# A change to a kernel

A Trainium2 kernel in raw Bass. Each change is traced through the code before it is run; then its result is given, and at the end why.

## The inputs

From the reference program:

~~~python
D_MODEL = 1024
BATCH = 1
SEQ = 512
DEPTH = 1
DEC_BATCH = 8
DEC_SEQ = 4
PAST_LEN = 4096
PAGE_SIZE = 128
N_META = 16
MIX_WIDTH = D_MODEL
GDN_WIDTH = MIX_WIDTH // 2
CONF_WIDTH = MIX_WIDTH - GDN_WIDTH
GDN_HEAD_DIM = 128
GDN_HEADS = GDN_WIDTH // GDN_HEAD_DIM
GDN_CONV = 4
GDN_CHUNK = 64
QKV_WIDTH = 3 * GDN_WIDTH
CONF_CONV = 31
IN_WIDTH = QKV_WIDTH + GDN_WIDTH + 2 * GDN_HEADS + 2 * CONF_WIDTH
N_KEYS = 128
N_EXPERTS = N_KEYS * N_KEYS
PEER_HEADS = 8
PEER_KEY_DIM = 128
PEER_TOPK = 16
PEER_BLOCK = 128
DT_MIN = 0.001
DT_MAX = 0.1
EPS = 1e-6
kernel_name = 'gdn_conformer_peer_hybrid_step'
_drawn_inputs = setup_inputs
def setup_inputs(seed: int = 0) -> dict:
    key = jax.random.key(seed)
    ks = jax.random.split(key, 24)
    f32 = jnp.float32
    def nrm(k, shape, scale):
        return scale * jax.random.normal(k, shape, f32)
    dt = jnp.exp(jax.random.uniform(ks[7], (DEPTH, GDN_HEADS), f32, math.log(DT_MIN), math.log(DT_MAX)))
    return {
        'x_prompt': nrm(ks[0], (BATCH, SEQ, D_MODEL), 1.0),
        'x_sample': nrm(ks[1], (DEC_BATCH, DEC_SEQ, D_MODEL), 1.0),
        'state_gdn': nrm(ks[2], (DEPTH, DEC_BATCH, GDN_HEADS, GDN_HEAD_DIM, GDN_HEAD_DIM), 0.05),
        'state_qkv_conv': nrm(ks[3], (DEPTH, DEC_BATCH, GDN_CONV - 1, QKV_WIDTH), 1.0),
        'state_conf_conv': nrm(ks[4], (DEPTH, DEC_BATCH, CONF_CONV - 1, CONF_WIDTH), 1.0),
        'meta_tokens': nrm(ks[5], (N_META, D_MODEL), 1.0),
        'norm_mix_w': 1.0 + nrm(ks[6], (DEPTH, D_MODEL), 0.02),
        'w_in': nrm(ks[8], (DEPTH, D_MODEL, IN_WIDTH), D_MODEL ** -0.5),
        'conv_qkv_w': nrm(ks[9], (DEPTH, GDN_CONV, QKV_WIDTH), GDN_CONV ** -0.5),
        'a_log': jnp.log(jax.random.uniform(ks[10], (DEPTH, GDN_HEADS), f32, 1.0, 16.0)),
        'dt_bias': dt + jnp.log(-jnp.expm1(-dt)),
        'gdn_norm_w': 1.0 + nrm(ks[11], (DEPTH, GDN_HEAD_DIM), 0.02),
        'conf_dw_w': nrm(ks[12], (DEPTH, CONF_CONV, CONF_WIDTH), CONF_CONV ** -0.5),
        'conf_dw_b': nrm(ks[13], (DEPTH, CONF_WIDTH), 0.02),
        'conf_ln_w': 1.0 + nrm(ks[14], (DEPTH, CONF_WIDTH), 0.02),
        'conf_ln_b': nrm(ks[15], (DEPTH, CONF_WIDTH), 0.02),
        'w_out': nrm(ks[16], (DEPTH, MIX_WIDTH, D_MODEL), MIX_WIDTH ** -0.5),
        'norm_ffn_w': 1.0 + nrm(ks[17], (DEPTH, D_MODEL), 0.02),
        'w_query': nrm(ks[18], (DEPTH, D_MODEL, PEER_HEADS * 2 * PEER_KEY_DIM), D_MODEL ** -0.5),
        'sub_keys': nrm(ks[19], (DEPTH, PEER_HEADS, 2, N_KEYS, PEER_KEY_DIM), PEER_KEY_DIM ** -0.5),
        'expert_u': nrm(ks[20], (DEPTH, N_EXPERTS, D_MODEL), D_MODEL ** -0.5),
        'expert_v': nrm(ks[21], (DEPTH, N_EXPERTS, D_MODEL), PEER_HEADS ** -0.5),
        'final_norm_w': 1.0 + nrm(ks[22], (D_MODEL,), 0.02),
    }
def setup_inputs(seed=0):
    import zlib
    import numpy as np
    out = dict(_drawn_inputs(seed))
    spreads = {}
    factors = {'gdn_norm_w': 36.311,
     'conf_ln_w': 29.482,
     'conf_ln_b': 30.477,
     'final_norm_w': 22.467,
     'norm_ffn_w': 16.386}
    for name, (base, spread) in spreads.items():
        noise = np.random.default_rng([zlib.crc32(name.encode()), seed]).standard_normal(out[name].shape)
        drawn = base * np.exp(spread * noise) if base else spread * noise
        out[name] = jnp.asarray(drawn.astype(out[name].dtype))
    for name, factor in factors.items():
        out[name] = (out[name] * factor).astype(out[name].dtype)
    return out
~~~

## The kernel

This version passes the check below. Parts that the changes do not touch are left out, as marked.

~~~python
from contextlib import ExitStack
import numpy as np
import concourse.bass as bass
from concourse import mybir
# ... lines 5 to 10 stand in the diff
P = 128
D = 1024
KT = D // P
META, SEQ, NSEQ, STEPS = 16, 512, 8, 4
TP = META + SEQ
TS = NSEQ * STEPS
NT = TP + TS
TB = 112
NTB = NT // TB
HALF = NT // 2
HEADS, DH = 4, 128
# ... lines 22 to 27 left out
CEXT = (CC - 1) + TP
CSEG = (CC - 1) + STEPS
PH, KD, NK, TOPK = 8, 128, 128, 16
NE = NK * NK
# ... lines 32 to 36 left out
SAMPLE = len(CHUNKS) - 1
WB = 256
GE = 2
NGRP = NK // GE
GB = 56
NGB = NT // GB
NG1, TURN2 = 18, 6
NGA = NG1 + TURN2 * (NGB // 2)
ISG = 4
NGF = NGRP - NGA
assert NT == NTB * TB and NT == NGB * GB and NG1 % 2 == 0 and TURN2 % 2 == 0 and NGF % 2 == 0
class Steps:
    def __init__(self, sem, counts):
        self.sem, self.counts, self.n = sem, counts, 0
    def op(self, ins, *name):
        ins.then_inc(self.sem, 1)
# ... lines 53 to 55 left out
        return ins
    def now(self, eng):
        if self.n:
            eng.wait_ge(self.sem, self.n)
    def wait(self, eng, *name):
        eng.wait_ge(self.sem, self.counts.get(name, 1))
def linear_blocks():
# ... lines 63 to 70 left out
    blocks += [("out", i, [("out", WB * i, WB)]) for i in range(D // WB)]
    blocks += [("query", i, [("query", WB * i, WB)]) for i in range(2 * PH * KD // WB)]
    return blocks
BLOCKS = linear_blocks()
GLUS = [b for b, x in enumerate(BLOCKS) if x[0] == "glu"]
UNIT0 = [0]
for _kind, _, _parts in BLOCKS:
    UNIT0.append(UNIT0[-1] + (NTB if _kind == "out" else 2 * sum(n for _, _, n in _parts) // P))
# ... lines 79 to 85 stand in the diff
               "query": w_query[0].rearrange("(k p) n -> p k n", p=P)}
    h2_dram = nc.dram_tensor("h2_dram", (NT, D), F32, kind="Internal").ap()
    gate_dram = nc.dram_tensor("gate_dram", (NGB, NK, NK, GB), F32, kind="Internal").ap()
    act_dram = nc.dram_tensor("act_dram", (GE * NGA, P, NT), F32, kind="Internal").ap()
    ctx = ExitStack()
    with ctx:
        def at(name, shape, dt, word):
            return nc.alloc_sbuf_tensor_at(name, shape, dt, offset=base + 4 * word)
        base = -(-nc.sbuf_base // 64) * 64
# ... lines 95 to 101 stand in the diff
            assert used[region] <= room
            return t
        ident = place("ident", [P, P])
        tri = place("tri", [P, P])
# ... lines 106 to 114 left out
        iota = place("iota", [P, P])
        cols = place("cols", [P, 61])
        dwcols = place("dwcols", [P, CC * NG])
        w_wrow = used["all"]
        wrow = place("wrow", [TB, D])
        w_xT = used["all"]
        xT = place("xT", [P, 2, KT, NT], F32R)
        WR = place("WR", [P, 2, 2, KT, WB], F32R)
        RAW = place("RAW", [P, 4, KT, WB])
        late = used["all"]
        raws = late - 4 * KT * WB
        used["x"] = used["m"] = used["t"] = used["g"] = used["e"] = used["n"] = late
        h = place("h", [TB, NTB, D], region="n")
        xn = place("xn", [TB, 2, D], region="n")
        sq = place("sq", [TB, D], region="n")
# ... lines 130 to 143 left out
        ctmp = place("ctmp", [P, NT], region="m")
# ... lines 145 to 150 left out
        gdn0 = used["m"]
        used["c"] = gdn0
# ... lines 153 to 157 left out
        used["d"] = gdn0
        used["d1"] = w_xT
        def delta_set(i, region):
            B = {}
            for name, shape in (("KH", [P, HEADS, DH]), ("KHT", [P, HEADS, P]), ("KE", [P, HEADS, DH]),
                                ("RA", [P, HEADS, 2, DH]), ("RB", [P, HEADS, 2, DH])):
                B[name] = place(f"{name}_{i}", shape, region=region)
            B["M"] = [place(f"M{m}_{i}", [P, HEADS, P], region=region) for m in range(8)]
            B["AT"] = place(f"AT_{i}", [P, HEADS, P], region=region)
            B["VN"] = place(f"VN_{i}", [P, HEADS, DH], region=region)
            return B
        SETS = [delta_set(0, "d"), delta_set(1, "d1")]
# ... lines 170 to 178 stand in the diff
        qT = place("qT", [P, 2, NT], region="t")
        keysT = place("keysT", [P, 2 * PH, NK], region="t")
        scores = place("scores", [TB, NTB, 2 * PH, NK], region="t")
        best = place("best", [TB, 2 * PH, TOPK], region="t")
# ... lines 183 to 186 left out
        topi = place("topi", [TB, PAIRS], U32, region="t")
        topa = place("topa", [TB, 2, PAIRS], U32, region="t")
        topf = place("topf", [TB, 2, PAIRS], region="t")
        pick = place("pick", [TB, NTB, 3, PAIRS], region="t")
# ... lines 191 to 198 stand in the diff
        CN = at("CN", [TB, NTB, CW], F32, m0)
        lnst = at("lnst", [TB, NTB, 6 + 2 + 2], F32, late + 1088)
        sqb = [at(f"sqb{i}", [P, NT], F32, m0 + 512 + 1024 * i) for i in range(2)]
        RA2 = at("RA2", [P, 3 * CW], F32, raws)
        KTM = at("KTM", [TS, NSEQ * DH], F32, w_xT + 512 * 3)
        assert SAMPLE % 2 == 1
        RA3 = at("RA3", [CC - 1 + TS, CW], F32, late + 1176 + 832)
        ONB = [at(f"ONB{i}", [P, HEADS, DH], F32, m0 - 2048 + 512 * i) for i in range(2)]
        mixf = [at(f"mixf{i}", [P, HEADS, P], F32, m0 - 1024 + 512 * i) for i in range(2)]
        keysrow = at("keysrow", [P, 2 * PH, KD], F32, used["n"])
# ... lines 209 to 215 stand in the diff
        VR1 = at("VR1", [P, 2, GE, D], F32R, wrs + 4 * KT * P)
        VR0 = at("VR0", [P, 2, GE, D], F32R, wrs)
        AR = place("AR", [P, 2, 2, GE, NT], F32R, region="e")
        Gt = place("Gt", [P, 2, NGB, GE * GB], region="e")
        actv = place("actv", [P, 2, NT], region="e")
        prod = place("prod", [P, 2, NT], region="e")
        yT = place("yT", [P, KT, NT], region="e")
        hf = place("hf", [TB, NTB, D], region="e")
        yo = place("yo", [TB, 2, D], region="e")
        fs = place("fs", [TB, 24], region="e")
        bank = [ctx.enter_context(nc.psum_tensor(f"bank{i}", [P, 512], F32)) for i in range(8)]
        def sem(name):
            return ctx.enter_context(nc.semaphore(name))
        V = Steps(sem("vector_done"), counts.setdefault("V", {}))
        A = Steps(sem("scalar_done"), counts.setdefault("A", {}))
        T = Steps(sem("tensor_done"), counts.setdefault("T", {}))
        G = Steps(sem("gpsimd_done"), counts.setdefault("G", {}))
        h_in = [sem(f"h_in{i}") for i in range(2)]
        row_in = [sem(f"row_in{i}") for i in range(3)]
        small_in = sem("small_in")
        raw_in = [sem(f"raw_in{i}") for i in range(4)]
# ... lines 237 to 248 stand in the diff
        a_high, a_low = sem("a_high"), sem("a_low")
        v_high, v_low = sem("v_high"), sem("v_low")
        y_mm, y_add = sem("y_mm"), sem("y_add")
        hf_in = sem("hf_in")
        y_out = [sem(f"y_out{i}") for i in range(2)]
        out_done = sem("out_done")
        h2_done = sem("h2_done")
        ss_in = [sem(f"ss_in{i}") for i in range(HEADS)]
        nb = len(BLOCKS)
        first = {k: next(b for b in range(nb) if BLOCKS[b][0] == k) for k in ("ab", "out", "query")}
        raw_count = []
        for b in range(nb):
# ... lines 261 to 307 left out
        def grant(eng, s_, n):
            eng.sem_inc(s_, n)
        class Grp:
            def __init__(self, k, turn=None, step=2):
                self.k, self.turn, self.step = k, turn, step
            def __add__(self, n):
                return Grp(self.k + n, self.turn, self.step)
            def __rmul__(self, m):
                return m * self.k if self.turn is None else self.turn * (self.step * m) + m * self.k
        def gate_slots(k, h):
            at_, halves = 2 * GE * k + h, 2 * GE * TURN2
            return range(GB // 2 * at_ // halves, GB // 2 * (at_ + 1) // halves)
        def par(g):
            return g.k % 2
        def half_of(g):
            return g.k // 2 if g.turn is None else g.turn * (g.step // 2) + g.k // 2
        def vbuf(q):
            return VR0 if q.k >= NGF and par(q) == 0 else VR1
        def unit_read(eng, u):
            b = max(b for b in range(nb) if UNIT0[b] <= u)
            (V if BLOCKS[b][0] == "out" else A).wait(eng, "unit", u)
# ... lines 329 to 342 left out
        def _(sp):
# ... lines 344 to 353 left out
            def load_row(w, s):
                sp.dma_start(wrow[:], w.to_broadcast([TB, D])).then_inc(s, 16)
            load_rows(h, h_in[0])
            load_row(norm_mix_w, row_in[0])
            def mixer_io():
                sp.dma_start(conf_sample[0][:, 0:CC - 1 - STEPS, :], state_conf[0][:, STEPS:CC - 1, :]
                             ).then_inc(out_done, 16)
                for hh in range(HEADS):
                    V.wait(sp, "low", first["out"] + hh // 2)
# ... lines 363 to 379 left out
            for b in range(nb):
                if b == first["out"] + 2:
# ... lines 382 to 387 left out
                    sp.dma_start(keysrow[:], sub_keys[0].rearrange("h p k d -> k (h p) d")).then_inc(h_in[1], 16)
                    load_row(norm_ffn_w, row_in[1])
                if b >= 4:
                    V.wait(sp, "low", b - 4)
# ... lines 392 to 394 left out
                                 ).then_inc(raw_in[b % 4], 16)
                    at_ += n
                if b == first["query"] + 5:
                    V.wait(sp, "h2", "last")
# ... lines 399 to 418 stand in the diff
                V.wait(sp, "low", nb - 4 + (g - nb) % 4)
                load_u(Grp(g))
            with sp.Fori(0, NG1 // 2, 1) as i:
                for k in range(2):
                    next_u(Grp(k + 2, i))
                    store_act(Grp(k, i))
            with sp.Fori(0, NGB // 2, 1) as i:
                for blk in range(2):
                    for k in range(TURN2 // 2 * blk, TURN2 // 2 * (blk + 1)):
                        next_u(Grp(NG1 + k + 2, i, TURN2))
                        store_act(Grp(NG1 + k, i, TURN2))
                    sp.wait_ge(gate_bank, i * (GB // 2) + ((blk + 1) * (GB // 4) + 4))
                    sp.dma_start(gate_dram[bass.ds(i * 2 + blk, 1)].rearrange("a p k n -> (a p) k n"),
                                 gblk[:, blk]).then_inc(gblk_out[blk], 16)
            def load_v(q, g):
                load(Vraw[:, par(q)], lambda k: Vw[:, k, :], g, v_in[par(q)])
# ... lines 435 to 441 stand in the diff
                sp.wait_ge(gblk_out[blk], 16 * (NGB // 2 + 1))
            for q in range(2):
                load_g(Grp(q), Grp(NGA + q))
            sp.dma_start(hf[:], h2_dram.rearrange("(t p) d -> p t d", p=TB)).then_inc(hf_in, 16)
            with sp.Fori(0, NGF // 2 - 1, 1) as i:
                for k in range(2):
                    q = Grp(k + 2, i)
                    next_u(q + NGA)
                    sp.wait_ge(a_mul, GE * (q + -1) + 2)
                    load_g(q, q + NGA)
                    sp.wait_ge(v_low, 1 * (q + -1))
# ... lines 453 to 459 stand in the diff
                    q = g + NGF
                    sp.wait_ge(a_mul, GE * (q + -1) + 2)
                    load(actC[:, k], lambda k_: act_dram[k_].rearrange("k p n -> p k n"), g, act_in[k])
                    load_g(q, g)
# ... lines 464 to 479 left out
        def _(pool):
# ... lines 481 to 528 left out
            op(pool.iota(iota[:], pattern=[[1, P]], base=0, channel_multiplier=0,
# ... lines 530 to 537 left out
            for c in range(NG - 1):
                if c == 2:
                    V.wait(pool, "low", first["out"] - 2)
                    op(pool.memset(gext[2][:, 0:CC - 1], 0.0))
                V.wait(pool, "glu", c)
                for j in range(CC):
                    w = dwcols[:, NG * j + c:NG * j + c + 1]
                    parts = conv_parts(cT[:, c, 0:TP], cT[:, c, TP:], gext[c][:, 0:CEXT], gext[c][:, CEXT:], j)
                    tmp = ctmp[:, 0:TP], ctmp[:, TP:].rearrange("p (q s) -> p q s", q=NSEQ)
                    for (d, x), t_ in zip(parts, tmp):
                        if j == 0:
                            G.op(pool.tensor_scalar(d, x, w, cols[:, 48 + c:49 + c], ALU.mult, ALU.add))
                        else:
                            G.op(pool.tensor_scalar(t_, x, w, None, ALU.mult))
                    G.now(pool)
                    if j:
                        for (d, x), t_ in zip(parts, tmp):
# ... lines 555 to 582 stand in the diff
            G.wait(pe, "ident")
            pe.wait_ge(small_in, 160)
            pe.transpose(bank[4][:, 0:61], crow[:], ident[0:61, 0:61])
            T.op(pe.transpose(bank[4][:, 128:128 + CC * NG], dwrow[:], ident[0:CC * NG, 0:CC * NG]), "cols")
            for c in range(NQ):
                last = pe.transpose(bank[5][:, 24 * c:24 * c + 24], sqkv[:, P * c:P * c + P], ident[0:24, 0:24])
            T.op(last, "sqT")
            for c in range(NG):
                for r in range(2):
                    last = pe.transpose(bank[6 + c // 2][:, 240 * (c % 2) + 120 * r:240 * (c % 2) + 120 * r + 120],
                                        sconf[:, r, P * c:P * c + P], ident[0:120, 0:120])
            T.op(last, "scT")
            def norm(k):
                for t in range(NTB):
                    V.wait(pe, "xn", k, t)
                    for i in range(2):
                        if t >= 2:
                            V.wait(pe, "xlow", k, t - 2, i)
                        for j in range(4):
                            last = pe.transpose(bank[2 * (t % 2) + i][:, j * TB:(j + 1) * TB],
                                                xn[:, t % 2, (4 * i + j) * P:(4 * i + j + 1) * P],
                                                ident[0:TB, 0:TB])
                        T.op(last, "xT", k, t, i)
            def linear(b):
                kind, _, parts = BLOCKS[b]
                V.wait(pe, "low", b)
                W = WR[:, b % 2]
                for u in range(UNIT0[b], UNIT0[b + 1]):
# ... lines 611 to 613 left out
                    for kt in range(KT):
                        for i, (pw, px) in enumerate(((0, 0), (0, 1), (1, 0))):
# ... lines 616 to 619 left out
                            else:
                                m, half = n // 2, n % 2
# ... lines 622 to 624 left out
            def scalars(b):
# ... lines 626 to 631 left out
                elif b == SC_CUM:
                    V.wait(pe, "g")
                    V.wait(pe, "gm")
                    for ci, (c0, c) in enumerate(CHUNKS):
                        s_ = ci == SAMPLE
# ... lines 637 to 664 left out
            def tile(ci):
                c0, c = CHUNKS[ci]
                s_ = ci == SAMPLE
# ... lines 668 to 815 left out
            for t in range(NTB):
# ... lines 817 to 821 left out
                for c in range(NG):
                    last = pe.transpose(bank[4 + t % 2][:, c * TB:(c + 1) * TB], CN[:, t, c * P:(c + 1) * P],
                                        ident[0:TB, 0:TB])
# ... lines 825 to 829 left out
            unit_read(pe, UNIT0[first["query"]] - 1)
            pe.wait_ge(h_in[1], 96)
            for i in range(4):
                for j in range(4):
                    last = pe.transpose(bank[4 + i][:, j * P:(j + 1) * P], keysrow[:, 4 * i + j, :], ident[:])
# ... lines 835 to 837 left out
            def score(ct):
                unit_read(pe, UNIT0[first["query"]] + 2 * ct + 1)
# ... lines 840 to 843 left out
                for t in range(NTB):
                    last = mm(bank[4 + 2 * (ct % 2) + t // 4][0:TB, (t % 4) * P:(t % 4) * P + P],
                              qT[:, ct % 2, t * TB:(t + 1) * TB], keysT[:, ct, :])
                T.op(last, "score", ct)
            for b in range(first["query"], nb):
                linear(b)
# ... lines 850 to 890 stand in the diff
                if t >= 2:
                    V.wait(pe, "pairT", t - 2)
                for i in range(3):
                    last = pe.transpose(bank[4 + t % 2][:, i * TB:(i + 1) * TB], pick[:, t, i, :], ident[0:TB, 0:TB])
# ... lines 895 to 911 stand in the diff
                pe.wait_ge(a_low, GE * q + GE)
                pe.wait_ge(v_low, 1 * q + 1)
                for u in range(2 * KT):
                    dt, half = u // 2, u % 2
                    if q.k < NGF:
                        bk = bank[4 + u % 4]
                        pe.wait_ge(y_add, 2 * KT * q + (u + 1))
                    else:
                        bk = bank[u % 8]
                        pe.wait_ge(y_add, 2 * KT * q + (u - 3))
                    for j in range(GE):
                        for i, (pw, pa) in enumerate(((0, 0), (0, 1), (1, 0))):
                            last = mm(bk[:, 0:HALF], VR[:, pw, j, dt * P:(dt + 1) * P],
                                      AR[:, par(q), pa, j, half * HALF:(half + 1) * HALF],
# ... lines 926 to 940 stand in the diff
            V.wait(pe, "y_all")
            for t in range(NTB):
                for i in range(2):
                    if t >= 2:
                        V.wait(pe, "hf", t - 2, i)
                    for j in range(4):
                        last = pe.transpose(bank[2 * (t % 2) + i][0:TB, j * P:(j + 1) * P],
                                            yT[:, 4 * i + j, t * TB:(t + 1) * TB], ident[:])
                    T.op(last, "y", t, i)
        @block.scalar
        def _(act):
            def fn(out, in_, f, *name, **kw):
                return A.op(act.activation(out, in_, f, **kw), *name)
            def high(b):
                n = sum(x[2] for x in BLOCKS[b][2])
                act.wait_ge(raw_in[b % 4], 16 * raw_count[b])
                if b >= 2:
                    T.wait(act, "unit", UNIT0[b - 1] - 1)
                fn(WR[:, b % 2, 0, :, 0:n], RAW[:, b % 4, :, 0:n], ACT.Copy, "high", b)
# ... lines 960 to 976 left out
            def evacuate(b):
                kind, i, _ = BLOCKS[b]
                for u in range(UNIT0[b], UNIT0[b + 1]):
                    n = u - UNIT0[b]
                    m, half = n // 2, n % 2
# ... lines 982 to 984 left out
                    T.wait(act, "unit", u)
# ... lines 986 to 1010 left out
                    elif kind == "glu":
                        if n == 0 and i == 1:
                            V.wait(act, "xn", 1, NTB - 1)
                        if n == 0 and i >= 2:
                            V.wait(act, "low", first["out"] - 2)
# ... lines 1016 to 1073 left out
            V.wait(act, "low", first["out"] - 1)
            for i in range(3):
                fn(RA2[0:QC - 1 + TS, 512 * i:512 * i + 512], bank[4 + i][0:QC - 1 + TS, :], ACT.Copy, "tails")
            def tile(ci):
                c0, c = CHUNKS[ci]
                s_ = ci == SAMPLE
# ... lines 1080 to 1133 left out
            for t in range(NTB):
# ... lines 1135 to 1139 left out
                mixed(("chigh", t), mixf[t % 2][:, :, 0:TB], xT[:, 0, HEADS:KT, t * TB:(t + 1) * TB])
# ... lines 1141 to 1145 left out
            for i in range(4):
                T.wait(act, "keys") if i == 0 else None
                fn(keysT[:, 4 * i:4 * i + 4, :], bank[4 + i][:, :].rearrange("p (k n) -> p k n", k=4), ACT.Copy,
                   "keys")
            for b in range(first["query"], nb):
                evacuate(b)
                if b + 2 < nb:
                    high(b + 2)
                for ct in (2 * (b - first["query"]), 2 * (b - first["query"]) + 1):
                    T.wait(act, "score", ct)
                    fn(scores[:, 0:4, ct, :], bank[4 + 2 * (ct % 2)][0:TB, :].rearrange("p (t n) -> p t n", t=4),
                       ACT.Copy)
                    fn(scores[:, 4, ct, :], bank[5 + 2 * (ct % 2)][0:TB, 0:P], ACT.Copy, "score", ct)
# ... lines 1159 to 1198 stand in the diff
                if j == 0:
                    act.wait_ge(y_mm, 2 * KT * q)
                act.activation(AR[:, par(q), 0, j, :], prod[:, j, :], ACT.Copy).then_inc(a_high, 1)
            def split_v(q):
# ... lines 1203 to 1212 stand in the diff
                blk, q = n // (GB // 4), n % (GB // 4)
                act.wait_ge(gate_mm, i * (GB // 2) + (n + 1 + ISG))
                if q == 0:
                    act.wait_ge(gblk_out[blk], i * 16 + 16)
                act.activation(gblk[:, blk, :, 4 * q:4 * q + 4],
                               bank[4 + n % 4][:, :].rearrange("p (k n) -> p n k", k=4), ACT.Copy
# ... lines 1219 to 1225 stand in the diff
                act.wait_ge(act_out[i], 16 * (NGA + 1))
            first_part(Grp(NGA))
            with act.Fori(0, NGF // 2 - 1, 1) as i:
                for k in range(2):
                    split_v(Grp(k, i))
                    first_part(Grp(k + 1 + NGA, i))
            split_v(Grp(NGF - 2))
            first_part(Grp(NGRP - 1), True)
            split_v(Grp(NGF - 1))
            with act.Fori(0, NGA // 2, 1) as i:
                for k in range(2):
                    q = Grp(NGF + k, i)
# ... lines 1238 to 1247 left out
        def _(dve):
            def op(ins, *name):
                return V.op(ins, *name)
            def chain(ins, *name):
                V.op(ins, *name)
                V.now(dve)
            tt = dve.tensor_tensor
            def low(b):
# ... lines 1256 to 1261 left out
            def norm(k):
# ... lines 1263 to 1267 left out
                def lows(t):
                    for i in range(2):
                        A.wait(dve, "xhigh", k, t, i)
                        o_ = (slice(None), slice(4 * i, 4 * i + 4), slice(t * TB, (t + 1) * TB))
# ... lines 1272 to 1322 left out
            for b in range(first["out"]):
                kind, i, _ = BLOCKS[b]
                if kind == "qkv":
                    for c in (2 * i, 2 * i + 1):
                        e = c % 2
                        A.wait(dve, "unit", UNIT0[b] + 2 * (c % 2) + 1)
# ... lines 1329 to 1340 left out
                elif kind == "glu":
# ... lines 1342 to 1344 left out
                    A.wait(dve, "unit", UNIT0[b] + 3)
# ... lines 1346 to 1370 left out
            def tile(ci):
                c0, c = CHUNKS[ci]
                s_ = ci == SAMPLE
# ... lines 1374 to 1519 left out
            for t in range(NTB):
                A.wait(dve, "chigh", t)
                o_ = (slice(None), slice(HEADS, KT), slice(t * TB, (t + 1) * TB))
# ... lines 1523 to 1525 left out
            for b in range(first["out"], first["query"]):
# ... lines 1527 to 1529 left out
                for t in range(NTB):
                    T.wait(dve, "unit", UNIT0[b] + t)
# ... lines 1532 to 1539 left out
            for t in range(NTB):
# ... lines 1541 to 1570 left out
                op(tt(hr, hr, gmax[:].unsqueeze(2).to_broadcast([TB, PH, TOPK]), ALU.subtract), "top", t)
# ... lines 1572 to 1574 left out
                for x in range(2):
                    chain(tt(eqa[:], iota[0:TB, 0:TOPK].unsqueeze(1).to_broadcast([TB, PAIRS, TOPK]),
                             topf[:, x, :].unsqueeze(2).to_broadcast([TB, PAIRS, TOPK]), ALU.is_equal))
                    chain(tt(sel[:].rearrange("p (h r) a -> p h r a", h=PH),
                             eqa[:].rearrange("p (h r) a -> p h r a", h=PH),
                             fv[:, :, x, :].unsqueeze(2).to_broadcast(sh), ALU.mult))
# ... lines 1581 to 1583 left out
            chain(dve.tensor_reduce(gsum[:], gv, AX.X, ALU.add))
            chain(dve.reciprocal(gsum[:], gsum[:]))
            op(tt(gv, gv, gsum[:].unsqueeze(3).to_broadcast([TB, NTB, PH, TOPK]), ALU.mult), "gates")
            for t in range(NTB):
# ... lines 1588 to 1595 stand in the diff
                    dve.wait_ge(gate_mm, i * (GB // 2) + (n + 1))
# ... lines 1597 to 1613 stand in the diff
                tt(prod[:, j, :].rearrange("p (b n) -> p b n", b=NGB), src.rearrange("p (b n) -> p b n", b=NGB),
                   Gt[:, par(q), :, j * GB:(j + 1) * GB], ALU.mult).then_inc(a_mul, 1)
            def low_a(q, j):
# ... lines 1617 to 1629 stand in the diff
                dve.wait_ge(act_in[par(q)], 16 * (half_of(q) + (1 - NGF // 2)))
                for j in range(GE):
                    gated(q, j, actC[:, par(q), j, :])
                for j in range(GE):
                    low_a(q, j)
            def sums(q):
                for u in range(2 * KT):
                    dt, half = u // 2, u % 2
                    y = yT[:, dt, half * HALF:(half + 1) * HALF]
                    dve.wait_ge(y_mm, 2 * KT * q + (2 * KT + u + 1))
                    tt(y, y, bank[4 + u % 4 if q.k < NGF else u % 8][:, 0:HALF], ALU.add).then_inc(y_add, 1)
            grant(dve, a_mul, 2)
            grant(dve, y_add, 4)
            dve.wait_ge(gblk_out[0], 16 * (NGB // 2 + 1))
            dve.wait_ge(gblk_out[1], 16 * (NGB // 2 + 1))
            chain(dve.memset(yT[:], 0.0))
            first_part(Grp(0))
            with dve.Fori(0, NGF // 2 - 1, 1) as i:
# ... lines 1648 to 1654 stand in the diff
            with dve.Fori(0, NGA // 2 - 1, 1) as i:
                for k in range(2):
                    stored_part(Grp(NGF + 1 + k, i))
                    sums(Grp(NGF + k, i))
            stored_part(Grp(NGRP - 1))
            sums(Grp(NGRP - 2))
            sums(Grp(NGRP - 1))
            dve.wait_ge(y_add, 2 * KT * NGRP + 4)
# ... lines 1663 to 1670 left out
            op(dve.tensor_scalar(fs[:, 8:8 + NTB], fs[:, 0:NTB], 1.0 / D, EPS, ALU.mult, ALU.add), "ms", 3)
# ... lines 1672 to 1674 left out
            for t in range(NTB):
                if t >= 2:
                    dve.wait_ge(y_out[t % 2], 16 * (t // 2))
                op(dve.scalar_tensor_tensor(yo[:, t % 2, :], hf[:, t, :], fs[:, 8 + t:9 + t], wrow[:],
                                            ALU.mult, ALU.mult), "yo", t)
INPUTS = ["x_prompt", "x_sample", "state_gdn", "state_qkv_conv", "state_conf_conv", "meta_tokens", "norm_mix_w",
          "w_in", "conv_qkv_w", "a_log", "dt_bias", "gdn_norm_w", "conf_dw_w", "conf_dw_b", "conf_ln_w",
          "conf_ln_b", "w_out", "norm_ffn_w", "w_query", "sub_keys", "expert_u", "expert_v", "final_norm_w"]
OUTPUTS = [(1, SEQ, D), (NSEQ, STEPS, D), (1, 1, HEADS, DH, DH), (1, 1, QC - 1, QKV), (1, 1, CC - 1, CW),
           (1, NSEQ, HEADS, DH, DH), (1, NSEQ, QC - 1, QKV), (1, NSEQ, CC - 1, CW)]
def kernel(**inputs):
    from concourse import bacc
    from concourse.bass_utils import run_bass_kernel_spmd
    counts = {}
    for _ in range(2):
# ... lines 1690 to 1696 stand in the diff
                for i, shape in enumerate(OUTPUTS)]
        build(nc, ins, outs, counts)
    r = run_bass_kernel_spmd(nc, [arrays], core_ids=[0])
    return tuple(r.results[0][f"out_{i}"] for i in range(len(OUTPUTS)))
~~~

## The check

Each version is built for the chip and then run in the instruction-level simulator with its race detector on. The run must end, and the outputs must be finite and agree with the reference within bounds. A version can fail by a data race, a semaphore race, a deadlock, NaN or inf, wrong values, a read of memory that it has not written, or a refusal by the build. The simulator fills memory that was never written with NaN and refuses most reads of bytes that still belong to an earlier tile.

## Change 1, to the kernel above

~~~diff
--- before.py
+++ after.py
@@ -5,6 +5,7 @@
 F32 = mybir.dt.float32
 F32R = mybir.dt.float32r
 U32 = mybir.dt.uint32
+BF16 = mybir.dt.bfloat16
 ALU = mybir.AluOpType
 ACT = mybir.ActivationFunctionType
 AX = mybir.AxisListType
@@ -79,7 +80,7 @@
 def build(nc, ins, outs, counts):
     (x_prompt, x_sample, state_gdn, state_qkv, state_conf, meta, norm_mix_w, w_in, conv_qkv_w, a_log,
      dt_bias, gdn_norm_w, conf_dw_w, conf_dw_b, conf_ln_w, conf_ln_b, w_out, norm_ffn_w, w_query,
-     sub_keys, expert_u, expert_v, final_norm_w) = ins
+     sub_keys, expert_uT, expert_v, final_norm_w) = ins
     (y_prompt, y_sample, gdn_prompt, qkv_prompt, conf_prompt, gdn_sample, qkv_sample, conf_sample) = outs
     WEIGHTS = {"in": w_in[0].rearrange("(k p) n -> p k n", p=P),
                "out": w_out[0].rearrange("(k p) n -> p k n", p=P),
@@ -95,7 +96,7 @@
         room = (nc.sbuf_top - base) // 4
         used = {"all": 0}
         def place(name, shape, dt=F32, region="all"):
-            words = int(np.prod(shape[1:]))
+            words = int(np.prod(shape[1:])) * mybir.dt.size(dt) // 4
             words = -(-words // 8) * 8
             t = at(name, shape, dt, used[region])
             used[region] += words
@@ -170,9 +171,9 @@
         assert used["d1"] <= w_xT + 2 * KT * NT
         m0 = gdn0 + 512 * 7
         OS = at("OS", [P, 2, HEADS, DH], F32, late)
-        pairT = place("pairT", [P, 4, NT], region="t")
-        used["g"] = used["t"]
-        ghi = place("ghi", [P, NT], F32R, region="t")
+        pairT = place("pairT", [P, 5, NT], region="t")
+        ghi = place("ghi", [P, NT], BF16, region="t")
+        iotab = place("iotab", [P, NK], BF16, region="t")
         used["g"] = used["t"]
         used["k"] = used["t"]
         eqa = place("eqa", [TB, PAIRS, TOPK], region="k")
@@ -191,8 +192,8 @@
         gsum = place("gsum", [TB, NTB, PH], region="t")
         gmax = place("gmax", [TB, PH], region="t")
         assert used["t"] <= room - 2 * NT
-        is1 = place("is1", [P, 4 * ISG, NK], F32R, region="g")
-        is2 = place("is2", [P, 4 * ISG, 2, NK], F32R, region="g")
+        is1 = place("is1", [P, 4 * ISG, NK], BF16, region="g")
+        is2 = place("is2", [P, 4 * ISG, 3, NK], BF16, region="g")
         assert used["g"] <= room - 2 * NT - 2 * GB * NK
         gblk = place("gblk", [P, 2, NK, GB], region="g")
         SS = [at(f"SS{i}", [P, NSEQ, DH], F32, raws + KT * WB + 1024 * i) for i in range(HEADS)]
@@ -209,7 +210,6 @@
         Uraw = at("Uraw", [P, 2, GE, D], F32, raws)
         Vraw = at("Vraw", [P, 2, GE, D], F32, raws + 2 * GE * D)
         wrs = raws - 4 * KT * WB
-        Ucopy = at("Ucopy", [P, 2, D], F32, raws + 2 * GE * D)
         actA = at("actA", [P, 2, NT], F32, room - 2 * NT)
         actC = at("actC", [P, 2, GE, NT], F32, raws)
         UT = at("UT", [P, 2, 2, KT, P], F32R, wrs)
@@ -237,12 +237,12 @@
         gate_mm = sem("gate_mm")
         gate_bank = sem("gate_bank")
         is_ready = sem("is_ready")
+        is1_ready = sem("is1_ready")
         gblk_out = [sem(f"gblk_out{i}") for i in range(2)]
         u_in = [sem(f"u_in{i}") for i in range(2)]
         v_in = [sem(f"v_in{i}") for i in range(2)]
         g_in = [sem(f"g_in{i}") for i in range(2)]
-        ut_mm, ut_high, ut_low = sem("ut_mm"), sem("ut_high"), sem("ut_low")
-        u_copy = sem("u_copy")
+        ut_high, ut_low = sem("ut_high"), sem("ut_low")
         act_out = [sem(f"act_out{i}") for i in range(2)]
         act_in = [sem(f"act_in{i}") for i in range(2)]
         s_mm, gelu_done, a_mul = sem("s_mm"), sem("gelu_done"), sem("a_mul")
@@ -399,20 +399,19 @@
                     sp.dma_start(h2_dram.rearrange("(t p) d -> p t d", p=TB), h[:]).then_inc(h2_done, 16)
             V.wait(sp, "xn", 2, NTB - 1)
             load_row(final_norm_w.rearrange("(a d) -> a d", a=1), row_in[2])
-            U = expert_u[0].rearrange("(p k) d -> p k d", p=NK)
             Vw = expert_v[0].rearrange("(p k) d -> p k d", p=NK)
             def load(dst, src, g, s_):
                 k0 = GE * g
                 sp.dma_start(dst, src(bass.ds(k0, GE))).then_inc(s_, 16)
             def load_u(g):
-                load(Uraw[:, par(g)], lambda k: U[:, k, :], g, u_in[par(g)])
+                load(Uraw[:, par(g)], lambda k: expert_uT[k].rearrange("k p t e -> p k (t e)"), g, u_in[par(g)])
             def next_u(g):
-                sp.wait_ge(ut_mm, 2 * GE * (g + -1))
+                sp.wait_ge(ut_low, GE * (g + -1))
                 load_u(g)
             def store_act(g):
                 for j in range(GE):
                     e = GE * g + j
-                    sp.wait_ge(gelu_done, 2 * e + 4)
+                    sp.wait_ge(gelu_done, 2 * e + 6)
                     sp.dma_start(act_dram[bass.ds(e, 1)].rearrange("a p n -> (a p) n"), actA[:, j, :]
                                  ).then_inc(act_out[j], 16)
             for g in range(2):
@@ -435,7 +434,7 @@
             def load_g(q, g):
                 load(Gt[:, par(q)].rearrange("p b (k n) -> p b k n", n=GB),
                      lambda k: gate_dram[:, :, k, :].rearrange("b p k n -> p b k n"), g, g_in[par(q)])
-            sp.wait_ge(ut_low, 2 * GE * NGA + 4)
+            V.wait(sp, "low", nb - 1)
             for q in range(2):
                 load_v(Grp(q), Grp(NGA + q))
             for blk in range(2):
@@ -453,7 +452,7 @@
                     load_v(q, q + NGA)
             for j in range(GE):
                 sp.wait_ge(act_out[j], 16 * (NGA + 1))
-            sp.wait_ge(ut_mm, 4 * NGRP)
+            sp.wait_ge(ut_low, NK)
             with sp.Fori(0, NGA // 2, 1) as i:
                 for k in range(2):
                     g = Grp(k, i)
@@ -555,28 +554,45 @@
                             G.op(pool.tensor_tensor(d, d, t_, ALU.add))
                         G.now(pool)
                 G.counts["cconv", c] = G.n
-            def low_u(g, j):
-                e = GE * g + j
-                pool.wait_ge(ut_high, 2 * e + 2)
-                pool.wait_ge(u_copy, 2 * e + 4)
-                pool.tensor_tensor(UT[:, j, 1].rearrange("p k n -> p (k n)"), Ucopy[:, j, :],
-                                   UT[:, j, 0].rearrange("p k n -> p (k n)").bitcast(F32), ALU.subtract
-                                   ).then_inc(ut_low, 2)
-            grant(pool, ut_low, 2)
-            with pool.Fori(0, NGA // 2, 1) as i:
+            def low_u(g, between=lambda n: None):
+                for j in range(GE):
+                    for half in range(2):
+                        between(2 * j + half)
+                    pool.wait_ge(ut_high, GE * g + (j + 1))
+                    pool.tensor_tensor(UT[:, j, 1].rearrange("p k n -> p (k n)"), Uraw[:, par(g), j, :],
+                                       UT[:, j, 0].rearrange("p k n -> p (k n)").bitcast(F32), ALU.subtract
+                                       ).then_inc(ut_low, 1)
+            def is1_of(i, n):
+                pool.wait_ge(gate_mm, i * (GB // 2) + (n + 1))
+                for k in range(4):
+                    col = i * (2 * GB) + (4 * n + k)
+                    last = pool.tensor_scalar(is1[:, (n % ISG) * 4 + k, :], iotab[:], pairT[:, 0, bass.ds(col, 1)],
+                                              None, ALU.is_equal)
+                last.then_inc(is1_ready, 1)
+            low_u(Grp(0))
+            with pool.Fori(0, NG1 // 2, 1) as i:
                 for k in range(2):
-                    for j in range(GE):
-                        low_u(Grp(k, i), j)
-            low_u(Grp(NGA), 0)
+                    low_u(Grp(k + 1, i))
+            V.wait(pool, "parts")
+            with pool.Fori(0, NGB // 2, 1) as i:
+                for k in range(TURN2):
+                    low_u(Grp(NG1 + 1 + k, i, TURN2),
+                          between=lambda h: [is1_of(i, n) for n in gate_slots(k, h)])
+            low_u(Grp(NGA + 1))
             def low_v(q):
                 VR = vbuf(q)
                 pool.wait_ge(v_high, 1 * q + 1)
                 pool.tensor_tensor(VR[:, 1], Vraw[:, par(q)], VR[:, 0].bitcast(F32), ALU.subtract
                                    ).then_inc(v_low, 1)
-            for first_q, n in ((0, NGF), (NGF, NGA)):
-                with pool.Fori(0, n // 2, 1) as i:
-                    for k in range(2):
-                        low_v(Grp(first_q + k, i))
+            with pool.Fori(0, NGF // 2 - 1, 1) as i:
+                for k in range(2):
+                    low_v(Grp(k, i))
+                    low_u(Grp(k + 2 + NGA, i))
+            low_v(Grp(NGF - 2))
+            low_v(Grp(NGF - 1))
+            with pool.Fori(0, NGA // 2, 1) as i:
+                for k in range(2):
+                    low_v(Grp(NGF + k, i))
         @block.tensor
         def _(pe):
             mm = pe.matmul
@@ -850,41 +866,27 @@
                 i = b - first["query"]
                 score(2 * i)
                 score(2 * i + 1)
-            def turn_u(g, j, free):
-                e = GE * g + j
-                for k in range(2):
-                    pe.wait_ge(free, 2 * e + (k + 1))
-                    for i in range(4):
-                        last = pe.transpose(bank[k][:, i * P:(i + 1) * P],
-                                            Uraw[:, par(g), j, (4 * k + i) * P:(4 * k + i + 1) * P], ident[:])
-                    last.then_inc(ut_mm, 1)
             def scores_of(g, j, half):
                 e = GE * g + j
-                pe.wait_ge(ut_low, 2 * e + 4)
+                if half == 0:
+                    pe.wait_ge(ut_low, e + 1)
                 pe.wait_ge(gelu_done, 2 * e + (half + 1))
                 for kt in range(KT):
                     for i, (pw, px) in enumerate(((0, 0), (0, 1), (1, 0))):
-                        last = mm(bank[2 + half][:, 0:HALF], UT[:, j, pw, kt, :],
+                        last = mm(bank[2 * j + half][:, 0:HALF], UT[:, j, pw, kt, :],
                                   xT[:, px, kt, half * HALF:(half + 1) * HALF],
                                   start=(kt == 0 and i == 0), stop=(kt == KT - 1 and i == 2))
                 last.then_inc(s_mm, 1)
-            def first_part(g, free, final=False, between=lambda n: None):
+            def first_part(g, between=lambda n: None):
                 for j in range(GE):
-                    nxt = (g, j + 1) if j + 1 < GE else (g + 1, 0)
-                    if not (final and j + 1 == GE):
-                        if nxt[1] == 0:
-                            pe.wait_ge(u_in[par(nxt[0])], 16 * (half_of(nxt[0]) + 1))
-                        turn_u(*nxt, free)
                     for half in range(2):
                         scores_of(g, j, half)
                         between(2 * j + half)
             grant(pe, s_mm, 2)
-            pe.wait_ge(u_in[0], 16)
             unit_read(pe, UNIT0[nb] - 1)
-            turn_u(Grp(0), 0, u_copy)
             with pe.Fori(0, NG1 // 2, 1) as i:
                 for k in range(2):
-                    first_part(Grp(k, i), u_copy)
+                    first_part(Grp(k, i))
             A.wait(pe, "score", 2 * PH - 1)
             for t in range(NTB):
                 V.wait(pe, "gates")
@@ -895,17 +897,18 @@
                 T.op(last, "pairT", t)
             def gates_of(i, n):
                 group_ = i * (GB // 2) + (n + 1)
+                pe.wait_ge(is1_ready, group_)
                 pe.wait_ge(is_ready, group_)
                 pe.wait_ge(gate_bank, group_)
                 for k in range(4):
                     s_ = (n % ISG) * 4 + k
                     o_ = bank[4 + n % 4][:, k * NK:(k + 1) * NK]
-                    mm(o_, is1[:, s_, :], is2[:, s_, 0, :], start=True, stop=False)
-                    last = mm(o_, is1[:, s_, :], is2[:, s_, 1, :], start=False, stop=True)
+                    for x in range(3):
+                        last = mm(o_, is1[:, s_, :], is2[:, s_, x, :], start=(x == 0), stop=(x == 2))
                 last.then_inc(gate_mm, 1)
             with pe.Fori(0, NGB // 2, 1) as i:
                 for k in range(TURN2):
-                    first_part(Grp(NG1 + k, i, TURN2), u_copy,
+                    first_part(Grp(NG1 + k, i, TURN2),
                                between=lambda h: [gates_of(i, n) for n in gate_slots(k, h)])
             def second_part(q):
                 VR = vbuf(q)
@@ -926,15 +929,15 @@
                                       start=(j == 0 and i == 0), stop=(j == GE - 1 and i == 2))
                     last.then_inc(y_mm, 1)
             grant(pe, y_mm, 2 * KT)
-            first_part(Grp(NGA), ut_low)
+            first_part(Grp(NGA))
             with pe.Fori(0, NGF // 2 - 1, 1) as i:
                 for k in range(2):
-                    first_part(Grp(k + 1 + NGA, i), ut_low)
+                    first_part(Grp(k + 1 + NGA, i))
                     second_part(Grp(k, i))
-            first_part(Grp(NGRP - 1), ut_low, True)
+            first_part(Grp(NGRP - 1))
             second_part(Grp(NGF - 2))
             second_part(Grp(NGF - 1))
-            pe.wait_ge(gelu_done, 2 * NK + 2)
+            pe.wait_ge(gelu_done, 2 * NK + 4)
             with pe.Fori(0, NGA // 2, 1) as i:
                 for k in range(2):
                     second_part(Grp(NGF + k, i))
@@ -1159,40 +1162,29 @@
             grant(act, gate_bank, 4)
             grant(act, gblk_out[0], 16)
             grant(act, gblk_out[1], 16)
-            grant(act, u_copy, 2)
-            grant(act, gelu_done, 2)
+            grant(act, gelu_done, 4)
             grant(act, act_out[0], 16)
             grant(act, act_out[1], 16)
-            def split_u(g, j, copy=False):
-                e = GE * g + j
-                for k in range(2):
-                    act.wait_ge(ut_mm, 2 * e + (k + 1))
-                    if k == 0:
-                        act.wait_ge(s_mm, 2 * e)
-                        if copy:
-                            act.wait_ge(ut_low, 2 * e)
-                    act.activation(UT[:, j, 0, 4 * k:4 * k + 4, :],
-                                   bank[k][:, :].rearrange("p (k n) -> p k n", k=4), ACT.Copy
-                                   ).then_inc(ut_high, 1)
-                    if copy:
-                        act.activation(Ucopy[:, j, 4 * k * P:4 * (k + 1) * P], bank[k][:, :], ACT.Copy
-                                       ).then_inc(u_copy, 1)
-            def first_part(g, final=False, copy=False, between=lambda n: None):
+            def split_u(g, j):
+                if j == 0:
+                    act.wait_ge(u_in[par(g)], 16 * (half_of(g) + 1))
+                act.activation(UT[:, j, 0].rearrange("p k n -> p (k n)"), Uraw[:, par(g), j, :], ACT.Copy
+                               ).then_inc(ut_high, 1)
+            def first_part(g, final=False, store=False, between=lambda n: None):
                 for j in range(GE):
                     e = GE * g + j
-                    nxt = (g, j + 1) if j + 1 < GE else (g + 1, 0)
-                    if not (final and j + 1 == GE):
-                        split_u(*nxt, copy)
-                    if copy:
+                    if store:
                         act.wait_ge(act_out[j], 16 * g + 16)
                     else:
                         act.wait_ge(a_mul, e + (1 - GE * NGA))
                     for half in range(2):
                         act.wait_ge(s_mm, 2 * e + (half + 3))
-                        act.activation((actA if copy else actv)[:, j, half * HALF:(half + 1) * HALF],
-                                       bank[2 + half][:, 0:HALF], ACT.Gelu).then_inc(gelu_done, 1)
+                        act.activation((actA if store else actv)[:, j, half * HALF:(half + 1) * HALF],
+                                       bank[2 * j + half][:, 0:HALF], ACT.Gelu).then_inc(gelu_done, 1)
+                        if half and not final:
+                            split_u(g + 1, j)
                         between(2 * j + half)
-                    if not copy:
+                    if not store:
                         high_a(g + -NGA, j)
             def high_a(q, j):
                 act.wait_ge(a_mul, GE * q + (j + 3))
@@ -1203,10 +1195,12 @@
                 act.wait_ge(v_in[par(q)], 16 * (half_of(q) + 1))
                 act.wait_ge(y_mm, 2 * KT * q + (0 if q.k >= NGF else 2 * KT))
                 act.activation(vbuf(q)[:, 0], Vraw[:, par(q)], ACT.Copy).then_inc(v_high, 1)
-            split_u(Grp(0), 0, True)
+            T.wait(act, "unit", UNIT0[nb] - 1)
+            for j in range(GE):
+                split_u(Grp(0), j)
             with act.Fori(0, NG1 // 2, 1) as i:
                 for k in range(2):
-                    first_part(Grp(k, i), copy=True)
+                    first_part(Grp(k, i), store=True)
             V.wait(act, "top", NTB - 1)
             fn(pick[:, :, 2, :], pick[:, :, 2, :], ACT.Exp, "gexp")
             def gates_of(i, n):
@@ -1219,7 +1213,7 @@
                                ).then_inc(gate_bank, 1)
             with act.Fori(0, NGB // 2, 1) as i:
                 for k in range(TURN2):
-                    first_part(Grp(NG1 + k, i, TURN2), copy=True,
+                    first_part(Grp(NG1 + k, i, TURN2), store=True,
                                between=lambda h: [gates_of(i, n) for n in gate_slots(k, h)])
             for i in range(2):
                 act.wait_ge(gblk_out[i], 16 * (NGB // 2 + 1))
@@ -1588,8 +1582,11 @@
                 T.wait(dve, "pairT", t)
                 chain(dve.tensor_copy(pairT[:, 0:3, t * TB:(t + 1) * TB],
                                       bank[4 + t % 2][:, 0:3 * TB].rearrange("p (x n) -> p x n", x=3)), "pairT", t)
-            chain(dve.tensor_copy(ghi[:], pairT[:, 2, :]))
-            chain(tt(pairT[:, 3, :], pairT[:, 2, :], ghi[:].bitcast(F32), ALU.subtract))
+            for x in (2, 3):
+                chain(dve.tensor_copy(ghi[:], pairT[:, x, :]))
+                chain(tt(pairT[:, x + 1, :], pairT[:, x, :], ghi[:], ALU.subtract))
+                chain(dve.tensor_copy(pairT[:, x, :], ghi[:]))
+            chain(dve.tensor_copy(iotab[:], iota[:]), "parts")
             grant(dve, gate_mm, ISG)
             with dve.Fori(0, NGB // 2, 1) as i:
                 for n in range(GB // 2):
@@ -1597,17 +1594,10 @@
                     for k in range(4):
                         s1 = (n % ISG) * 4 + k
                         col = i * (2 * GB) + (4 * n + k)
-                        dve.tensor_scalar(is1[:, s1, :], iota[:], pairT[:, 0, bass.ds(col, 1)], None, ALU.is_equal)
-                        for x, part in enumerate((ghi[:].bitcast(F32), pairT[:, 3, :])):
-                            last = dve.tensor_scalar(is2[:, s1, x, :], iota[:], pairT[:, 1, bass.ds(col, 1)],
-                                                     part[:, bass.ds(col, 1)], ALU.is_equal, ALU.mult)
+                        for x in range(3):
+                            last = dve.tensor_scalar(is2[:, s1, x, :], iotab[:], pairT[:, 1, bass.ds(col, 1)],
+                                                     pairT[:, 2 + x, bass.ds(col, 1)], ALU.is_equal, ALU.mult)
                     last.then_inc(is_ready, 1)
-            def split_u(g, j):
-                e = GE * g + j
-                for k in range(2):
-                    dve.wait_ge(ut_high, 2 * e + (k + 1))
-                    tt(UT[:, j, 1, 4 * k:4 * k + 4, :], bank[k][:, :].rearrange("p (k n) -> p k n", k=4),
-                       UT[:, j, 0, 4 * k:4 * k + 4, :].bitcast(F32), ALU.subtract).then_inc(ut_low, 1)
             def gated(q, j, src):
                 if j == 0:
                     dve.wait_ge(g_in[par(q)], 16 * (half_of(q) + 1))
@@ -1617,13 +1607,9 @@
                 dve.wait_ge(a_high, GE * q + (j + 1))
                 tt(AR[:, par(q), 1, j, :], prod[:, j, :], AR[:, par(q), 0, j, :].bitcast(F32),
                    ALU.subtract).then_inc(a_low, 1)
-            def first_part(q, final=False):
-                g = q + NGA
+            def first_part(q):
                 for j in range(GE):
-                    nxt = (g, j + 1) if j + 1 < GE else (g + 1, 0)
-                    if not (final and j + 1 == GE):
-                        split_u(*nxt)
-                    dve.wait_ge(gelu_done, 2 * (GE * g + j) + 4)
+                    dve.wait_ge(gelu_done, 2 * (GE * (q + NGA) + j) + 6)
                     gated(q, j, actv[:, j, :])
                     low_a(q, j)
             def stored_part(q):
@@ -1648,7 +1634,7 @@
                 for k in range(2):
                     first_part(Grp(k + 1, i))
                     sums(Grp(k, i))
-            first_part(Grp(NGF - 1), True)
+            first_part(Grp(NGF - 1))
             sums(Grp(NGF - 2))
             stored_part(Grp(NGF))
             sums(Grp(NGF - 1))
@@ -1690,7 +1676,10 @@
         nc = bacc.Bacc("TRN2", target_bir_lowering=False, num_devices=1)
         arrays, ins = {}, []
         for name in INPUTS:
-            a = np.ascontiguousarray(inputs[name])
+            a = np.asarray(inputs[name])
+            if name == "expert_u":
+                a = a.reshape(NK, NK, KT, P).transpose(1, 3, 2, 0)
+            a = np.ascontiguousarray(a)
             arrays[f"in_{name}"] = a
             ins.append(nc.dram_tensor(f"in_{name}", a.shape, F32, kind="ExternalInput").ap())
         outs = [nc.dram_tensor(f"out_{i}", shape, F32, kind="ExternalOutput").ap()
~~~

### Trace

**Step 1, hunks in order.**
- BF16 is named, and `expert_u` becomes `expert_uT`.
- `place` scales words by dtype size.
- `pairT` goes from 4 to 5 rows. `ghi` becomes BF16, and `iotab` is new. `is1` and `is2` become BF16, with three parts in `is2`.
- `Ucopy`, `ut_mm` and `u_copy` go; `is1_ready` comes.
- SP: new U source, `next_u` on `ut_low`, `store_act` at +6, `load_v` behind `low` of block `nb - 1`, `actC` loads behind `ut_low` of `NK`.
- Pool: `low_u` for every group, plus `is1_of`.
- PE: the U transposes go, scores move to `bank[2 * j + half]`, gates take three matmuls.
- ACT: `split_u` copies Uraw to UT; `gelu_done` grant is 4.
- DVE: gate parts, `is2` only, no `split_u`.
- Host: `expert_u` is transposed.

**Step 2, sizes.** NT = 16+512+32 = 560, HALF = 280, NGB = 10, NGA = 18+6*5 = 48, NGRP = 64, NGF = 16.

**Step 3, host layout.** Does the new layout give UT what the transposes gave? `reshape(NK, NK, KT, P).transpose(1, 3, 2, 0)` turns expert p*128+k, feature t*128+d into [k, d, t, p]. The load `"k p t e -> p k (t e)"` puts feature d on partitions and (t, expert) along the row. `UT[:, j, pw, kt, :]` is then features by experts, the lhsT wanted. The t and e strides merge.

**Step 4, Uraw.** `raws` starts RAW, whose slots hold 8*256 = 2048 words; Uraw par g is slot g, and Vraw is slots 2 and 3. The first loads wait on the `low` of the last block in each slot. `load_v` waits `V.wait(sp, "low", nb - 1)`, which covers slots 2 and 3. Ucopy, the other user there, is gone. `next_u` for g = 2 waits `ut_low` >= 2, both halves of group 0; for g = 63 it waits 124, through group 61. ACT's Uraw read precedes through `ut_high`. Each reload comes after its readers.

**Step 5, UT.** Is UT overwritten while in use? UT occupies WR half 0. Its first write follows `T.wait(act, "unit", UNIT0[nb] - 1)`, the last linear matmul. Later `split_u(g + 1, j)` runs after `act.wait_ge(s_mm, 2 * e + (half + 3))` with half 1: grant 2 plus 2e+2, so both score halves of e are complete. Those waited `ut_low` >= e+1, hence Pool's read and write of that slot are ordered too. Pool waits `ut_high` >= 2g+j+1, exactly e+1. VR0 shares UT: `split_v` at q = 16 waits `y_mm` >= 256, grant 16 plus 15 second parts, and PE issues the scores of group 63 before second part 14. Closed.

**Step 6, score banks.** Element e uses banks 2j and 2j+1, last used by e-2. The wait 2e+half+1 less grant 4 is 2(e-2)+half+1 gelus, precisely that bank's reader. For e = 0 and 1 the values 1 to 4 come from the grant, issued on ACT after the evacuations, and PE also has `unit_read`. Consumers moved to match: `store_act` 2e+6, DVE 2e+6, final PE wait 260 = 256+4. Gates and second parts stay on banks 4 to 7 until then.

**Step 7, gates.** Slots n%4 align since 28%4 = 0. `is1_of` waits `gate_mm` >= 28i+n+1; with DVE's grant of 4, that is the matmuls of n-4. Could a PE increment meet the first wait in place of the grant? PE needs `is_ready`, which DVE raises after granting. PE waits `is1_ready` >= 28i+n+1, one per slot. Only the fourth Pool operation increments; the Trainium skill's GPSIMD page says completion needs all eight cores, each running its own share in sequence, so the fourth completing covers the first three.

**Step 8, Pool's new reads.** `iotab` and `pairT` are written by DVE before the chained `"parts"`, on which Pool waits. Integers up to 127 are exact in bf16. Parts: x = 2 leaves hi in row 2 and the rest in row 3; x = 3 leaves mid in row 3 and the rest in row 4. Three 8-bit parts cover fp32. The `is2` scalars are both fp32, meeting the shared-dtype rule. Both gate matmul operands are bf16 into fp32 PSUM. GPSIMD touches SBUF only.

**Step 9, deadlock in gates.** Trip i = 0, k = 0: Pool has finished `low_u` through group 18, then waits `parts`. DVE reaches that after PE's 18 groups, which need only groups 0 to 17. Pool issues slots (0,0) and (0,1) before waiting for `ut_high` of group 19, j = 0. ACT does that split after slot (0,0), whose PE matmuls need from Pool only `is1` already made. A middle slot needs `gate_mm` of n-4, three or four halves back, already reachable by PE. SP has loaded group g+1 before `store_act` of g. On the last trip, i = 4, k = 5, Pool makes group 48. No circle forms.

**Step 10, deadlock in fused groups.** Pool: low_u 49, low_v 0, low_u 50, low_v 1. ACT: first 48 (splits 49), split_v 0, first 49 (splits 50), split_v 1. The orders match. PE: first 48, first 49, second 0, first 50. split_v 1 needs `y_mm` 32, second 0 complete; that needs low_v 0, a_low, and DVE sums 0, which follow gelus of 49, already issued by ACT. SP's load of 50 waits `ut_low` 98, available after group 48. At the end ACT's `final` skips group 64, and Pool's seven trips end at 63, then low_v 14 and 15. `ut_low` totals 128 = NK, so `actC` loads over Uraw pass after its readers.

**Step 11, aliases.** Region t grows 560-280+64 = 344 words; the total cannot be formed because placements are left out. Region g's end falls: 6144 words become 1024+3072. `is1` and `is2` overlie qT and later, dead once DVE reaches `parts`. The aliases of the shifted qT, keysT and scores with earlier norm buffers depend on left-out lines. Region e reuse follows `gblk_out` of 96, after every gate matmul.

**Step 12, weighing.** No printed line yields a fault. The riskiest new access is ACT's overwrite of `UT[:, j, 0]` for the next group, closed by `act.wait_ge(s_mm, 2 * e + (half + 3))`. What remains is the 344-word shift through unseen lines and the builder accepting Pool's register-indexed scalar. The forecast is a pass.

Verdict before the run: it passes the check (chance of passing: 84 in 100).

### Result

The version passed the check.

## Why change 1 passed

A near version deadlocked:

~~~text
DeadlockException: Deadlock detected!
simulate(): machine quiescent with 6 timeline(s) still parked — deadlock:
  Core 0: PE waits for PL, PL waits for ACT, ACT waits for PE.
  The program has branches, so an instruction said to be still to come may never run.
  Core 0: PE is stuck at I-6774 (EventSemaphore, just before kernel.py:907): is1_ready (Sem117) is 0 and must be >= 1. PL I-1427 (TensorScalarPtr, kernel.py:569) would add 1, but comes 9 instructions after I-1400, where PL is stuck; 27 more instructions would add to it.
[cut]
~~~

From that version to this one:

~~~diff
--- before.py
+++ after.py
@@ -557,10 +557,10 @@
             def low_u(g, between=lambda n: None):
                 for j in range(GE):
+                    for half in range(2):
+                        between(2 * j + half)
                     pool.wait_ge(ut_high, GE * g + (j + 1))
                     pool.tensor_tensor(UT[:, j, 1].rearrange("p k n -> p (k n)"), Uraw[:, par(g), j, :],
                                        UT[:, j, 0].rearrange("p k n -> p (k n)").bitcast(F32), ALU.subtract
                                        ).then_inc(ut_low, 1)
-                    for half in range(2):
-                        between(2 * j + half)
             def is1_of(i, n):
                 pool.wait_ge(gate_mm, i * (GB // 2) + (n + 1))
~~~

The order on the Pool queue is the fragile point. Entering the gate loop, the first call is `low_u(Grp(NG1 + 1 + k, i, TURN2)` with k = 0, so group 19. For j = 0 it waits `ut_high` >= 2*19 + 1 = 39.

ACT raises that in `split_u(g + 1, j)`, during half 1 of `first_part` for group 18. After half 0, however, ACT runs slot 0 of its `gates_of`, which waits `gate_mm` >= 0 + 0 + 1 + 4 = 5. DVE's grant supplies 4, so the fifth must come from PE's slot 0. PE first waits `is1_ready` >= 1, which only Pool raises.

`between(2 * j + half)` stands before `pool.wait_ge(ut_high, ...)`. `gate_slots(0, 0)` is slot 0 and `gate_slots(0, 1)` is slot 1, so Pool makes both `is1` slots before it can block on ACT.

The near version put those two lines after the subtraction. Its message shows the circle: PE stuck with `is1_ready` at 0, the would-be increment I-1427 standing 9 instructions after I-1400, where Pool is stuck, and ACT waiting for PE. I-1400 is likely the `ut_high` wait and ACT's likely `gate_mm`; the part of the message printed here names neither. The 27 further instructions match the 28 slots per trip.

The rule comes from the code and message: a queue cannot pass a wait to reach the increment that would release it. The chip is not run.

The trace in hindsight. The forecast was right. Step 9 decided it: Pool "issues slots (0,0) and (0,1) before waiting for `ut_high` of group 19, j = 0", and ACT splits only "after slot (0,0)". That is the edge whose reversal deadlocked the near version. Step 12 nevertheless named the `UT[:, j, 0]` overwrite as the riskiest access; its quoted wait does cover it, since 2e + 4 less the grant of 2 is both halves of element e. Step 11 left the 344-word shift of the t region to left-out lines, and step 12 left open the register-indexed Pool scalar. The pass settles both for the build and simulator, not for the chip.

To carry over. When work is moved onto an in-order queue between waits on another engine, write out that queue's order at the first trip of each loop, and check that each increment another engine needs precedes any wait which that engine must satisfy later, itself or through a third engine.
